# A change to a kernel

A Trainium2 kernel in Tile for eight cores. Each change is traced through the code before it is run; then its result is given, and at the end why.

## The inputs

From the reference program:

~~~python
D_MODEL = 1024
BATCH = 1
SEQ = 2048
DEPTH = 1
CHUNK = 64
POOL_WIDTH = D_MODEL // 2
POOL_GROUPS = 4
POOL_GROUP_DIM = POOL_WIDTH // POOL_GROUPS
POOL_WINDOWS = (2, 4, 8, 16)
CONV_WIDTH = D_MODEL // 2
CONV_K = 31
D_FF = 4 * D_MODEL
IN_COLS = POOL_WIDTH + 2 * CONV_WIDTH + 2 * D_MODEL
EPS = 1e-6
kernel_name = "hybrid_pool_conformer_conv_gated_block"
_drawn_inputs = setup_float32
def setup_float32(seed: int = 0) -> dict:
    key = jax.random.key(0)
    ks = jax.random.split(key, 20)
    L, D = DEPTH, D_MODEL
    nrm = lambda k, shape, fan_in: jax.random.normal(k, shape, jnp.float32) * (fan_in ** -0.5)
    gain = lambda k, shape: 1.0 + 0.05 * jax.random.normal(k, shape, jnp.float32)
    return {
        "x": jax.random.normal(ks[0], (BATCH, SEQ, D), jnp.float32),
        "norm_mix_pre": gain(ks[1], (L, D)),
        "w_in": nrm(ks[2], (L, D, IN_COLS), D),
        "pool_w": nrm(ks[3], (L, POOL_GROUPS, POOL_GROUP_DIM, POOL_GROUP_DIM), POOL_GROUP_DIM),
        "pool_scale": gain(ks[4], (L, POOL_WIDTH)),
        "w_pool_out": nrm(ks[5], (L, POOL_WIDTH, D), POOL_WIDTH),
        "conv_w": nrm(ks[6], (L, CONV_K, CONV_WIDTH), CONV_K),
        "conv_b": 0.02 * jax.random.normal(ks[7], (L, CONV_WIDTH), jnp.float32),
        "conv_ln_g": gain(ks[8], (L, CONV_WIDTH)),
        "conv_ln_b": 0.02 * jax.random.normal(ks[9], (L, CONV_WIDTH), jnp.float32),
        "w_conv_out": nrm(ks[10], (L, CONV_WIDTH, D), CONV_WIDTH),
        "w_o": nrm(ks[11], (L, D, D), D),
        "norm_mix_post": gain(ks[12], (L, D)),
        "norm_mlp_pre": gain(ks[13], (L, D)),
        "w_up": nrm(ks[14], (L, D, D_FF), D),
        "w_down": nrm(ks[15], (L, D_FF, D), D_FF),
        "norm_mlp_post": gain(ks[16], (L, D)),
    }
def setup_float32(seed=0):
    import zlib
    import numpy as np
    out = dict(_drawn_inputs(seed))
    spreads = {}
    factors = {'conv_b': 3.583, 'conv_ln_b': 6.818}
    for name, (base, spread) in spreads.items():
        noise = np.random.default_rng([zlib.crc32(name.encode()), seed]).standard_normal(out[name].shape)
        drawn = base * np.exp(spread * noise) if base else spread * noise
        out[name] = __import__('jax').numpy.asarray(drawn.astype(out[name].dtype))
    for name, factor in factors.items():
        out[name] = (out[name] * factor).astype(out[name].dtype)
    return out
def setup_inputs():
    return {k: jnp.asarray(v).astype(jnp.bfloat16) for k, v in setup_float32(0).items()}
~~~

## The kernel

This version passes the check below. Lines that stand in the diff are not repeated here, as marked.

~~~python
# ... lines 1 to 3 stand in the diff
BF = mybir.dt.bfloat16
F32 = mybir.dt.float32
ACT = mybir.ActivationFunctionType
ALU = mybir.AluOpType
D = 1024
S = 2048
R = 256
H = 32
# ... lines 12 to 26 stand in the diff
    out = outs[0]
    x = ins["x"]
    pid_s = nc.sync.partition_id()
# ... lines 30 to 46 stand in the diff
        def seq(name, shape, dt_):
            n = mybir.dt.size(dt_)
            for d_ in shape[1:]:
                n *= d_
            t = at(name, shape, dt_, eoff[0])
            eoff[0] += (n + 31) // 32 * 32
# ... lines 53 to 77 stand in the diff
            nc.sync.dma_start(out=t[:], in_=src)
            return t
# ... lines 80 to 143 stand in the diff
        v = seq("v", [128, 4, RH], BF)
# ... lines 145 to 175 stand in the diff
            wn = 2 << g
            tmp = sp.tile([128, 16], F32, name="ptmp")
            nc.gpsimd.tensor_tensor(tmp[:], cur[:, H:H + 16], cst[:, 1 + g * 16:17 + g * 16], ALU.mult)
# ... lines 179 to 313 stand in the diff
                inc = cc.remote_dma_broadcast_einops(every[:], res[:, rt, :], remote_sem=recv, repeat="R p f -> S p R f")
                cc.wait_inc(recv, inc, acquire=[every[:]])
            o = out[0, :, :].rearrange("(r t p) f -> t p r f", r=8, t=2)
            nc.sync.dma_start(out=o[rt], in_=every[:])
~~~

## The check

Each version is built for the chip and then run in the instruction-level simulator with its race detector on. The run must end, and the outputs must be finite and agree with the reference within bounds. A version can fail by a data race, a semaphore race, a deadlock, NaN or inf, wrong values, a read of memory that it has not written, or a refusal by the build. The simulator fills memory that was never written with NaN and refuses most reads of bytes that still belong to an earlier tile. Tile gives a tile its slot at its first write; tiles of one tag take their slots in the order in which the code first writes them, while other ready work may be reordered; a deadlock over slots is found when the kernel is built. The race detector takes semaphore waits and drains, with what follows from them, as order. Queue order serves between TensorE's matmuls and transposes, except in the row-tile case below; on another engine it does not order a compute instruction's write after an earlier compute instruction's read, whatever the distance. It also counts as data races, when nothing orders them, two engines on one PSUM bank and 32-partition quadrant, reads included; two matmuls from different row tiles of one tiling mode into one bank and quadrant; and two Pool instructions in which different Q7 cores both read or both write the same 16 partitions, the cores being counted from each operand's start partition. A wait on an engine's compute instruction covers its earlier compute instructions. Most reads of SBUF or PSUM bytes last written under another tensor's name are refused, padding included.

## Change 1, to the kernel above

~~~diff
--- before.py
+++ after.py
@@ -1,3 +1,4 @@
+import contextlib
 import numpy as np
 import concourse.bass as bass
 from concourse import mybir
@@ -12,15 +13,18 @@
 RH = R + H
 FF = 4096
 EPS = 1e-6
+KB = 1024
+VW = 284
 def input_shard_spec():
     return {}
 def _consts():
-    t = np.zeros((8, 128, 65), np.float32)
+    t = np.zeros((8, 128, 97), np.float32)
     for c in range(8):
         t[c, :, 0] = 0.0 if c == 0 else 1.0
         for g, w in enumerate((2, 4, 8, 16)):
             for i in range(16):
                 t[c, :, 1 + g * 16 + i] = 1.0 / min(c * R + i + 1, w)
+        t[c, :, 65:97] = np.tile(np.eye(32, dtype=np.float32), (4, 1))
     return t
 def kernel(tc, ins, outs):
     nc = tc.nc
@@ -30,17 +34,12 @@
     pid_a = nc.scalar.partition_id()
     cst_d = nc.inline_tensor(_consts(), name="cst_tab")
     idn_d = nc.inline_tensor(np.eye(128, dtype=np.float32), name="idn_tab")
-    import contextlib
     with contextlib.ExitStack() as ctx:
         cp = ctx.enter_context(tc.sbuf_pool(name="cp", bufs=1))
         sp = ctx.enter_context(tc.sbuf_pool(name="sp", bufs=2))
-        KB = 1024
         A0, B0, C0, D0, E0 = 0, 56 * KB, 72 * KB, 88 * KB, 136 * KB
         offs = {}
         def at(name, shape, dt_, off):
-            n = 1
-            for d_ in shape[1:]:
-                n *= d_
             offs[name] = off
             return cp.tile(shape, dt_, name=name, tag=name, offset=off)
         eoff = [E0]
@@ -53,25 +52,21 @@
             return t
         ps = ctx.enter_context(tc.psum_pool(name="ps", bufs=4))
         pn = ctx.enter_context(tc.psum_pool(name="pn", bufs=2))
+        def pst(name, dt_=F32):
+            return ps.tile([128, 512], dt_, name=name, tag="mm")
         xa = seq("xa", [128, 2, D], BF)
         xh = seq("xh", [H, D], BF)
+        cst = seq("cst", [128, 97], F32)
+        idf = seq("idf", [128, 128], F32)
+        idb = seq("idb", [128, 128], BF)
+        g1r = seq("g1r", [8, 128], BF)
+        nc.gpsimd.dma_start(out=idf[:], in_=idn_d[:, :])
         nc.sync.dma_start(out=xa[:, 0, :], in_=x[0, bass.ds(pid_s * R, 128), :])
-        nc.scalar.dma_start(out=xh[:], in_=x[0, bass.ds((pid_a * R + (S - H)) % S, H), :])
-        nc.sync.dma_start(out=xa[:, 1, :], in_=x[0, bass.ds(pid_s * R + 128, 128), :])
-        cst = seq("cst", [128, 65], F32)
+        nc.scalar.dma_start(out=xa[:, 1, :], in_=x[0, bass.ds(pid_a * R + 128, 128), :])
+        nc.gpsimd.dma_start(out=g1r[:], in_=ins["norm_mix_pre"][0, :].rearrange("(r p) -> r p", p=128))
+        nc.sync.dma_start(out=xh[:], in_=x[0, bass.ds((pid_s * R + (S - H)) % S, H), :])
         nc.scalar.dma_start(out=cst[:], in_=cst_d[bass.ds(pid_a, 1), :, :].rearrange("o p f -> (o p) f"))
-        idf = seq("idf", [128, 128], F32)
-        nc.gpsimd.dma_start(out=idf[:], in_=idn_d[:, :])
-        idb = seq("idb", [128, 128], BF)
-        nc.vector.tensor_copy(idb[:], idf[:])
-        vrow = seq("vrow", [32, 128], BF)
-        for nm, r0, n in (("norm_mix_pre", 0, 8), ("norm_mlp_pre", 8, 8), ("pool_scale", 16, 4),
-                          ("conv_b", 20, 4), ("conv_ln_g", 24, 4), ("conv_ln_b", 28, 4)):
-            nc.gpsimd.dma_start(out=vrow[r0:r0 + n, :], in_=ins[nm][0, :].rearrange("(r p) -> r p", p=128))
-        cwr = seq("cwr", [124, 128], BF)
-        nc.gpsimd.dma_start(out=cwr[:], in_=ins["conv_w"][0, :, :].rearrange("k (c p) -> (k c) p", p=128))
-        pw = seq("pw", [128, 4, 128], BF)
-        nc.gpsimd.dma_start(out=pw[:], in_=ins["pool_w"][0, :, :, :].rearrange("g c d -> c g d"))
+        nc.scalar.preload_act_table(ACT.Sigmoid)
         w_in = ins["w_in"][0, :, :].rearrange("(k p) n -> p k n", p=128)
         def wload(src, k, n, nm, off):
             t = at(nm, [128, k, n], BF, off)
@@ -80,64 +75,96 @@
         glu_w = []
         for c in range(2):
             t = at(f"wglu{c}", [128, 8, 2, 256], BF, A0 + 8 * KB * c)
-            for h in range(2):
+            for h in (1, 0):
                 nc.sync.dma_start(out=t[:, :, h, :], in_=w_in[:, :, 512 + h * 512 + c * 256: 512 + h * 512 + c * 256 + 256])
             glu_w.append(t)
+        cwr = seq("cwr", [128, 4, 32], BF)
+        nc.gpsimd.memset(cwr[:], 0.0)
+        cw = ins["conv_w"]
+        nc.gpsimd.dma_start(out=cwr[0:16, 1:4, :], in_=cw[0, 0:3, :].rearrange("j (G c) -> G j c", c=32))
+        for q in range(1, 8):
+            nc.gpsimd.dma_start(out=cwr[16 * q:16 * q + 16, :, :], in_=cw[0, 4 * q - 1:4 * q + 3, :].rearrange("j (G c) -> G j c", c=32))
+        vrow = seq("vrow", [24, 128], BF)
+        for nm, r0, n in (("pool_scale", 0, 4), ("conv_b", 4, 4), ("conv_ln_g", 8, 4), ("conv_ln_b", 12, 4), ("norm_mlp_pre", 16, 8)):
+            nc.scalar.dma_start(out=vrow[r0:r0 + n, :], in_=ins[nm][0, :].rearrange("(r p) -> r p", p=128))
         wpool = wload(w_in[:, :, 0:512], 8, 512, "wpool", A0 + 16 * KB)
-        wg = [wload(w_in[:, :, 1536 + 512 * i: 1536 + 512 * (i + 1)], 8, 512, f"wg{i}", A0 + (24 + 8 * i) * KB) for i in range(4)]
+        pw = seq("pw", [128, 4, 128], BF)
+        wg = [wload(w_in[:, :, 1536 + 512 * i: 1536 + 512 * (i + 1)], 8, 512, f"wg{i}", A0 + (24 + 8 * i) * KB) for i in range(2)]
+        nc.scalar.dma_start(out=pw[:], in_=ins["pool_w"][0, :, :, :].rearrange("g c d -> c g d"))
+        wg += [wload(w_in[:, :, 1536 + 512 * i: 1536 + 512 * (i + 1)], 8, 512, f"wg{i}", A0 + (24 + 8 * i) * KB) for i in range(2, 4)]
         wpo = wload(ins["w_pool_out"][0, :, :].rearrange("(k p) n -> p k n", p=128), 4, 1024, "wpo", B0)
         wco = wload(ins["w_conv_out"][0, :, :].rearrange("(k p) n -> p k n", p=128), 4, 1024, "wco", B0 + 8 * KB)
         w_o = ins["w_o"][0, :, :].rearrange("(k p) n -> p k n", p=128)
         wo = [wload(w_o[:, 4 * i:4 * i + 4, :], 4, 1024, f"wo{i}", C0 + 8 * KB * i) for i in range(2)]
         w_up = ins["w_up"][0, :, :].rearrange("(k p) n -> p k n", p=128)
-        wup = [wload(w_up[:, :, 512 * i:512 * (i + 1)], 8, 512, f"wup{i}", D0 + 8 * KB * i if i < 6 else A0 + 8 * KB * (i - 6)) for i in range(2)]
+        def load_up(i):
+            off = D0 + 8 * KB * i if i < 6 else A0 + 8 * KB * (i - 6)
+            return wload(w_up[:, :, 512 * i:512 * (i + 1)], 8, 512, f"wup{i}", off)
+        wup = [load_up(i) for i in range(5)]
         gpost = seq("gpost", [128, D], BF)
         nc.gpsimd.dma_start(out=gpost[:], in_=ins["norm_mix_post"][0:1, :].to_broadcast([128, D]))
         gmlp = seq("gmlp", [128, D], BF)
         nc.gpsimd.dma_start(out=gmlp[:], in_=ins["norm_mlp_post"][0:1, :].to_broadcast([128, D]))
-        mhalf = seq("mhalf", [128, 2], F32)
-        nc.gpsimd.memset(mhalf[:], -0.5)
         ones = seq("ones", [128, 128], BF)
-        nc.gpsimd.memset(ones[:], 1.0)
-        vT = seq("vT", [128, 32], F32)
-        pt = ps.tile([128, 512], BF, name="pt", tag="mm")
-        nc.tensor.transpose(pt[:, :32], vrow[:], idb[:32, :32])
-        nc.vector.tensor_copy(vT[:], pt[:, :32])
-        cwT = seq("cwT", [128, 124], F32)
-        pt2 = ps.tile([128, 512], BF, name="pt2", tag="mm")
-        nc.tensor.transpose(pt2[:, :124], cwr[:], idb[:124, :124])
-        nc.vector.tensor_copy(cwT[:], pt2[:, :124])
-        def rstd_of(ss, n, nm, np_=128, w=1):
-            ms = sp.tile([128, 2], F32, name=nm + "_ms", tag="ms")
-            nc.vector.tensor_scalar(ms[:np_, :w], ss, 1.0 / n, EPS, ALU.mult, ALU.add)
-            rs = sp.tile([128, 2], F32, name=nm + "_rs", tag="rs")
-            nc.gpsimd.tensor_tensor(rs[:np_, :w], ms[:np_, :w], mhalf[:np_, :w], ALU.pow)
+        nc.vector.memset(ones[:], 1.0)
+        mhalf = seq("mhalf", [128, 256], F32)
+        nc.vector.memset(mhalf[:], -0.5)
+        onf = seq("onf", [128, 128], F32)
+        nc.vector.memset(onf[:], 1.0)
+        warm = at("warm", [128, 512], BF, B0)
+        nc.vector.memset(warm[:], 0.0)
+        nc.vector.tensor_copy(idb[:], idf[:])
+        pw0 = pst("pwarm")
+        for i in range(14):
+            nc.tensor.matmul(pw0[:], lhsT=ones[:], rhs=warm[:], start=True, stop=True)
+        def pow_half(dst, src, w):
+            nc.gpsimd.tensor_tensor(dst, src, mhalf[:src.shape[0], :w], ALU.pow)
+        def small(nm):
+            return sp.tile([128, 1], F32, name=nm, tag=nm)
+        hT = seq("hT", [128, 8, RH], BF)
+        dgs = [seq(f"dg{i}", [128, 128], BF) for i in range(3)]
+        g1T = seq("g1T", [128, 8], F32)
+        ptg = pst("ptg", BF)
+        nc.tensor.transpose(ptg[:, :8], g1r[:], idb[:8, :8])
+        ss = [small(f"ss{i}") for i in range(4)]
+        junk = sp.tile([128, D], BF, name="junk", tag="junk", bufs=1)
+        nc.scalar.activation(junk[:], xa[:, 1, :], ACT.Square, accum_out=ss[1][:])
+        junk = sp.tile([128, D], BF, name="junk", tag="junk", bufs=1)
+        nc.vector.tensor_tensor_reduce(junk[:], xa[:, 0, :], xa[:, 0, :], 1.0, 0.0, ALU.mult, ALU.add, ss[0][:])
+        junk = sp.tile([128, D], BF, name="junk", tag="junk", bufs=1)
+        nc.scalar.activation(junk[:H, :512], xh[:, 512:], ACT.Square, accum_out=ss[3][:H, :])
+        def diag_of(i, n):
+            ms = small(f"ms{i}")
+            nc.vector.tensor_scalar(ms[:n, :], ss[i][:n, :], 1.0 / D, EPS, ALU.mult, ALU.add)
+            rs = small(f"rs{i}")
+            pow_half(rs[:n, :], ms[:n, :], 1)
             return rs
-        hT = seq("hT", [128, 8, RH], BF)
-        parts = [(xh[:, :], H, 0), (xa[:, 0, :], 128, H), (xa[:, 1, :], 128, H + 128)]
-        diags = []
-        for i, (xt, n, c0) in enumerate(parts):
-            ss = sp.tile([128, 1], F32, name=f"ss{i}")
-            junk = sp.tile([128, D], BF, name=f"junk{i}", tag="junk", bufs=1)
-            if i == 1:
-                nc.vector.tensor_tensor_reduce(junk[:n, :], xt, xt, 1.0, 0.0, ALU.mult, ALU.add, ss[:n, :])
+        rs0 = diag_of(0, 128)
+        nc.vector.tensor_scalar(dgs[0][:], idb[:], rs0[:], None, ALU.mult)
+        rs1 = diag_of(1, 128)
+        nc.vector.tensor_scalar(dgs[1][:], idb[:], rs1[:], None, ALU.mult)
+        junk = sp.tile([128, D], BF, name="junk", tag="junk", bufs=1)
+        nc.vector.tensor_tensor_reduce(junk[:H, :512], xh[:, :512], xh[:, :512], 1.0, 0.0, ALU.mult, ALU.add, ss[2][:H, :])
+        nc.vector.tensor_tensor(ss[2][:H, :], ss[2][:H, :], ss[3][:H, :], ALU.add)
+        rs2_ = diag_of(2, H)
+        nc.vector.tensor_scalar(dgs[2][:H, :H], idb[:H, :H], rs2_[:H, :], cst[:H, 0:1], ALU.mult, ALU.mult)
+        nc.vector.tensor_copy(g1T[:], ptg[:, :8])
+        pTs = []
+        for k in range(8):
+            if k % 4 == 0:
+                pTa = pn.tile([128, D], F32, name="pTa", tag="nat")
+                pTs += [pTa[:, 0:512], pTa[:, 512:1024]]
+            elif k % 4 > 1:
+                pTs.append(pst("pT")[:])
+        for k in range(8):
+            for i in (0, 1):
+                nc.tensor.matmul(pTs[k][:, H + 128 * i:H + 128 * i + 128], lhsT=xa[:, i, k * 128:(k + 1) * 128], rhs=dgs[i][:], start=True, stop=True)
+        for k in range(8):
+            nc.tensor.matmul(pTs[k][:, 0:H], lhsT=xh[:, k * 128:(k + 1) * 128], rhs=dgs[2][:H, :H], start=True, stop=True)
+            if k % 2 == 0:
+                nc.vector.tensor_scalar(hT[:, k, :], pTs[k][:, :RH], g1T[:, k:k + 1], None, ALU.mult)
             else:
-                nc.scalar.activation(junk[:n, :], xt, ACT.Square, accum_out=ss[:n, :])
-            rs = rstd_of(ss[:n, :], D, f"n1_{i}", n)
-            dg = seq(f"dg{i}", [128, 128], BF)
-            if i == 0:
-                nc.vector.tensor_scalar(dg[:n, :n], idb[:n, :n], rs[:n, 0:1], cst[:n, 0:1], ALU.mult, ALU.mult)
-            else:
-                nc.vector.tensor_scalar(dg[:n, :n], idb[:n, :n], rs[:n, 0:1], None, ALU.mult)
-            diags.append(dg)
-        for k in range(8):
-            p = ps.tile([128, 512], F32, name="pT", tag="mm")
-            for i, (xt, n, c0) in enumerate(parts):
-                nc.tensor.matmul(p[:, c0:c0 + n], lhsT=xt[:, k * 128:(k + 1) * 128], rhs=diags[i][:n, :n], start=True, stop=True)
-            if k % 2 == 0:
-                nc.vector.tensor_scalar(hT[:, k, :], p[:, :RH], vT[:, k:k + 1], None, ALU.mult)
-            else:
-                nc.scalar.activation(hT[:, k, :], p[:, :RH], ACT.Copy, scale=vT[:, k:k + 1])
+                nc.scalar.activation(hT[:, k, :], pTs[k][:, :RH], ACT.Copy, scale=g1T[:, k:k + 1])
         def mm(p, w, rhs, nk):
             for k in range(nk):
                 nc.tensor.matmul(p, lhsT=w(k), rhs=rhs(k), start=(k == 0), stop=(k == nk - 1))
@@ -145,31 +172,48 @@
         for ct in range(4):
             w = glu_w[ct // 2]
             cs = slice((ct % 2) * 128, (ct % 2) * 128 + 128)
-            pg = ps.tile([128, 512], F32, name="pg", tag="mm")
+            pg = pst("pg")
             mm(pg[:, :RH], lambda k: w[:, k, 1, cs], lambda k: hT[:, k, :], 8)
-            sg = sp.tile([128, RH], BF, name="sg")
+            sg = sp.tile([128, RH], BF, name="sg", tag="bh", bufs=4)
             nc.scalar.activation(sg[:], pg[:, :RH], ACT.Sigmoid)
-            pa = ps.tile([128, 512], F32, name="pa", tag="mm")
+            pa = pst("pa")
             mm(pa[:, :RH], lambda k: w[:, k, 0, cs], lambda k: hT[:, k, :], 8)
             nc.vector.tensor_tensor(v[:, ct, :], pa[:, :RH], sg[:], ALU.mult)
-        dgs = [at(f"dgs{i}", [128, 31, 128], BF, D0 + (16 + 8 * i) * KB) for i in range(4)]
-        for ct in range(4):
-            for k in range(31):
-                j = k * 4 + ct
-                if k % 2:
-                    nc.gpsimd.tensor_scalar(dgs[ct][:, k, :], idb[:], cwT[:, j:j + 1], None, ALU.mult)
+        vT = seq("vT", [128, 24], F32)
+        pt = pst("pt", BF)
+        nc.tensor.transpose(pt[:, :24], vrow[:], idb[:24, :24])
+        nc.tensor.transpose(pt[:, 128:256], cwr[:].rearrange("p j c -> p (j c)"), idb[:])
+        nc.vector.tensor_copy(vT[:], pt[:, :24])
+        wq = seq("wq", [128, 128], BF)
+        nc.vector.tensor_copy(wq[:], pt[:, 128:256])
+        msk = seq("msk", [128, 32], BF)
+        nc.vector.tensor_copy(msk[:], cst[:, 65:97])
+        vs = seq("vs", [128, 4, R], BF)
+        V = seq("V", [128, 4, 4, VW], BF)
+        sga = seq("sga", [128, 8, R], BF)
+        sgb = seq("sgb", [128, 8, R], BF)
+        wst = at("wst", [128, 128, 32], BF, D0 + 40 * KB)
+        for h in range(4):
+            hs = slice(32 * h, 32 * h + 32)
+            nc.gpsimd.tensor_tensor(wst[:, hs, :], msk[:, None, :].to_broadcast([128, 32, 32]),
+                                    wq[:, hs, None].to_broadcast([128, 32, 32]), ALU.mult)
+        for g in range(4):
+            for j in range(4):
+                o_, i_ = V[32 * j:32 * j + 32, g, :, :], v[32 * g:32 * g + 32, :, 1 + j:1 + j + VW]
+                if j == 3:
+                    nc.scalar.copy(o_, i_)
                 else:
-                    nc.vector.tensor_scalar(dgs[ct][:, k, :], idb[:], cwT[:, j:j + 1], None, ALU.mult)
+                    nc.vector.tensor_copy(o_, i_)
         pooled = seq("pooled", [128, 4, R], BF)
         for g in range(4):
-            pu = ps.tile([128, 512], F32, name="pu", tag="mm")
+            pu = pst("pu")
             mm(pu[:, :RH], lambda k: wpool[:, k, g * 128:(g + 1) * 128], lambda k: hT[:, k, :], 8)
-            u = sp.tile([128, RH], F32, name="u")
+            u = sp.tile([128, RH], F32, name="u", tag="f1k", bufs=6)
             nc.scalar.copy(u[:], pu[:, :RH])
             cur, lo = u, 0
             for j in range(g + 1):
                 sh = 1 << j
-                nxt = sp.tile([128, RH], F32, name=f"ws{j}", tag="ws")
+                nxt = sp.tile([128, RH], F32, name=f"ws{j}", tag="f1k", bufs=6)
                 lo += sh
                 nc.gpsimd.tensor_tensor(nxt[:, lo:], cur[:, lo:], cur[:, lo - sh:RH - sh], ALU.add)
                 cur = nxt
@@ -179,135 +223,178 @@
             nc.gpsimd.tensor_tensor(pooled[:, g, 0:16], tmp[:], u[:, H:H + 16], ALU.subtract)
             nc.vector.scalar_tensor_tensor(pooled[:, g, 16:], cur[:, H + 16:], 1.0 / wn, u[:, H + 16:], ALU.mult, ALU.subtract)
         mixed = seq("mixed", [128, 4, R], BF)
-        vc = seq("vc", [128, 4, R], F32)
         vcb = seq("vcb", [128, 4, R], BF)
         vsq = seq("vsq", [128, 4, R], BF)
-        sga = seq("sga", [128, 8, R], BF)
-        sgb = seq("sgb", [128, 8, R], BF)
         def gates(dst, half, ts):
             for t in ts:
-                pgt = ps.tile([128, 512], F32, name="pgt", tag="mm")
+                pgt = pst("pgt")
                 w = wg[half * 2 + t // 4]
                 mm(pgt[:, :R], lambda k: w[:, k, (t % 4) * 128:(t % 4) * 128 + 128], lambda k: hT[:, k, H:], 8)
                 nc.scalar.activation(dst[:, t, :], pgt[:, :R], ACT.Sigmoid)
         gates(sga, 0, range(8))
         for ct in range(4):
-            pc = ps.tile([128, 512], F32, name="pc", tag="mm")
-            for k in range(31):
-                nc.tensor.matmul(pc[:, :R], lhsT=dgs[ct][:, k, :], rhs=v[:, ct, 2 + k:2 + k + R], start=(k == 0), stop=(k == 30))
-            nc.vector.tensor_scalar(vc[:, ct, :], pc[:, :R], vT[:, 20 + ct:21 + ct], None, ALU.add)
-            nc.vector.tensor_copy(vcb[:, ct, :], vc[:, ct, :])
-            nc.scalar.activation(vsq[:, ct, :], vc[:, ct, :], ACT.Square)
+            pc = pst("pc")
+            for q in range(8):
+                for g in range(4):
+                    nc.tensor.matmul(pc[32 * g:32 * g + 32, :R], lhsT=wst[:, q * 16 + ct * 4 + g, :], rhs=V[:, g, ct, 4 * q:4 * q + R],
+                                     start=(q == 0), stop=(q == 7), tile_position=(0, 32 * g))
+            nc.scalar.activation(vsq[:, ct, :], pc[:, :R], ACT.Square, bias=vT[:, 4 + ct:5 + ct])
+            nc.vector.tensor_scalar(vcb[:, ct, :], pc[:, :R], vT[:, 4 + ct:5 + ct], None, ALU.add)
         for g in range(4):
-            pm = ps.tile([128, 512], F32, name="pm", tag="mm")
+            pm = pst("pm")
             nc.tensor.matmul(pm[:, :R], lhsT=pw[:, g, :], rhs=pooled[:, g, :], start=True, stop=True)
-            nc.scalar.activation(mixed[:, g, :], pm[:, :R], ACT.Copy, scale=vT[:, 16 + g:17 + g])
-        mA = seq("mA", [128, 8, R], BF)
-        for t in range(8):
-            pA = ps.tile([128, 512], F32, name="pA", tag="mm")
-            mm(pA[:, :R], lambda k: wpo[:, k, t * 128:(t + 1) * 128], lambda k: mixed[:, k, :], 4)
-            nc.vector.tensor_tensor(mA[:, t, :], pA[:, :R], sga[:, t, :], ALU.mult)
-        wup += [wload(w_up[:, :, 512 * i:512 * (i + 1)], 8, 512, f"wup{i}", D0 + 8 * KB * i if i < 6 else A0 + 8 * KB * (i - 6)) for i in range(2, 8)]
-        st = ps.tile([128, 512], F32, name="st", tag="mm")
-        for rt in range(2):
-            rs_ = slice(rt * 128, rt * 128 + 128)
-            for ct in range(4):
-                nc.tensor.matmul(st[:, rt:rt + 1], lhsT=vcb[:, ct, rs_], rhs=ones[:, 0:1], start=(ct == 0), stop=(ct == 3))
-            for ct in range(4):
-                nc.tensor.matmul(st[:, 2 + rt:3 + rt], lhsT=vsq[:, ct, rs_], rhs=ones[:, 0:1], start=(ct == 0), stop=(ct == 3))
+            nc.scalar.activation(mixed[:, g, :], pm[:, :R], ACT.Copy, scale=vT[:, g:g + 1])
+        st = pst("st")
+        for ct in range(4):
+            nc.tensor.matmul(st[:, 0:R], lhsT=ones[:], rhs=vcb[:, ct, :], start=(ct == 0), stop=(ct == 3))
+        for ct in range(4):
+            nc.tensor.matmul(st[:, R:2 * R], lhsT=ones[:], rhs=vsq[:, ct, :], start=(ct == 0), stop=(ct == 3))
+        mu = seq("mu", [128, R], F32)
+        lrs = seq("lrs", [128, R], F32)
+        var = sp.tile([128, R], F32, name="var", tag="f1k", bufs=6)
+        nc.scalar.activation(var[:], st[:, 0:R], ACT.Square, scale=1.0 / 512)
+        nc.vector.tensor_scalar(mu[:], st[:, 0:R], 1.0 / 512, None, ALU.mult)
+        nc.vector.scalar_tensor_tensor(var[:], st[:, R:2 * R], 1.0 / 512, var[:], ALU.mult, ALU.subtract)
+        nc.vector.tensor_scalar(var[:], var[:], 0.0, EPS, ALU.max, ALU.add)
+        pow_half(lrs[:], var[:], R)
         gates(sgb, 1, range(8))
-        mu = seq("mu", [128, 2], F32)
-        nc.vector.tensor_scalar(mu[:], st[:, 0:2], 1.0 / 512, None, ALU.mult)
-        mu2 = seq("mu2", [128, 2], F32)
-        nc.vector.tensor_tensor(mu2[:], mu[:], mu[:], ALU.mult)
-        var = seq("var", [128, 2], F32)
-        nc.vector.scalar_tensor_tensor(var[:], st[:, 2:4], 1.0 / 512, mu2[:], ALU.mult, ALU.subtract)
-        nc.vector.tensor_scalar(var[:], var[:], 0.0, EPS, ALU.max, ALU.add)
-        lrs = seq("lrs", [128, 2], F32)
-        nc.gpsimd.tensor_tensor(lrs[:], var[:], mhalf[:], ALU.pow)
-        lmr = seq("lmr", [128, 2], F32)
-        nc.vector.tensor_tensor(lmr[:], mu[:], lrs[:], ALU.mult)
-        onf = seq("onf", [128, 128], F32)
-        nc.gpsimd.memset(onf[:], 1.0)
-        pb = ps.tile([128, 512], F32, name="pb", tag="mm")
-        bc = seq("bc", [128, 512], F32)
-        for q, src in ((0, lrs), (1, lmr)):
-            for rt in range(2):
-                df = sp.tile([128, 128], F32, name="df")
-                nc.vector.tensor_scalar(df[:], idf[:], src[:, rt:rt + 1], None, ALU.mult)
-                nc.tensor.matmul(pb[:, q * 256 + rt * 128: q * 256 + rt * 128 + 128], lhsT=onf[:], rhs=df[:], start=True, stop=True)
-        nc.vector.tensor_copy(bc[:], pb[:])
-        vs = seq("vs", [128, 4, R], BF)
-        for ct in range(4):
-            t1 = sp.tile([128, R], F32, name="ln1", tag="ln")
-            t2 = t3 = t1
-            nc.vector.tensor_tensor(t1[:], vc[:, ct, :], bc[:, 0:256], ALU.mult)
-            nc.vector.tensor_tensor(t2[:], t1[:], bc[:, 256:512], ALU.subtract)
-            nc.vector.tensor_scalar(t3[:], t2[:], vT[:, 24 + ct:25 + ct], vT[:, 28 + ct:29 + ct], ALU.mult, ALU.add)
-            t4 = sp.tile([128, R], BF, name="ln4")
-            nc.scalar.activation(t4[:], t3[:], ACT.Sigmoid)
-            nc.vector.tensor_tensor(vs[:, ct, :], t3[:], t4[:], ALU.mult)
+        cen = []
+        for ct in range(4):
+            t1 = sp.tile([128, R], F32, name="cen", tag="f1k", bufs=6)
+            nc.vector.tensor_tensor(t1[:], vcb[:, ct, :], mu[:], ALU.subtract)
+            cen.append(t1)
+        for ct in range(4):
+            yl = sp.tile([128, R], BF, name="yl", tag="bh", bufs=4)
+            nc.vector.tensor_tensor(yl[:], cen[ct][:], lrs[:], ALU.mult)
+            t4 = sp.tile([128, R], BF, name="ln4", tag="bh", bufs=4)
+            nc.scalar.activation(t4[:], yl[:], ACT.Sigmoid, scale=vT[:, 8 + ct:9 + ct], bias=vT[:, 12 + ct:13 + ct])
+            nc.vector.tensor_scalar(yl[:], yl[:], vT[:, 8 + ct:9 + ct], vT[:, 12 + ct:13 + ct], ALU.mult, ALU.add)
+            nc.vector.tensor_tensor(vs[:, ct, :], yl[:], t4[:], ALU.mult)
+        wup += [load_up(i) for i in range(5, 8)]
         mg = seq("mg", [128, 8, R], BF)
         for t in range(8):
-            pB = ps.tile([128, 512], F32, name="pB", tag="mm")
+            pA = pst("pA")
+            mm(pA[:, :R], lambda k: wpo[:, k, t * 128:(t + 1) * 128], lambda k: mixed[:, k, :], 4)
+            nc.vector.tensor_tensor(mg[:, t, :], pA[:, :R], sga[:, t, :], ALU.mult)
+        for t in range(8):
+            pB = pst("pB")
             mm(pB[:, :R], lambda k: wco[:, k, t * 128:(t + 1) * 128], lambda k: vs[:, k, :], 4)
-            t5 = sp.tile([128, R], BF, name="mb")
+            t5 = sp.tile([128, R], BF, name="mb", tag="bh", bufs=4)
             nc.vector.tensor_tensor(t5[:], pB[:, :R], sgb[:, t, :], ALU.mult)
-            nc.vector.tensor_tensor(mg[:, t, :], t5[:], mA[:, t, :], ALU.add)
-        x1 = at("x1", [128, 2, D], F32, offs["vc"])
+            nc.vector.tensor_tensor(mg[:, t, :], t5[:], mg[:, t, :], ALU.add)
+        w_dn = ins["w_down"][0, :, :].rearrange("(k p) n -> p k n", p=128)
+        wdn = [wload(w_dn[:, 4 * i:4 * i + 4, :], 4, 1024, f"wdn{i}", [A0 + 16 * KB, A0 + 24 * KB, A0 + 32 * KB, A0 + 40 * KB, A0 + 48 * KB, B0, B0 + 8 * KB][i]) for i in range(7)]
+        x1 = at("x1", [128, 2, D], F32, offs["pooled"])
+        x1b = at("x1b", [128, 2, D], BF, offs["v"])
         h2T = at("h2T", [128, 8, R], BF, offs["hT"])
-        for rt in range(2):
+        bc2 = seq("bc2", [128, R], F32)
+        ups = at("ups", [128, 32, R], BF, offs["V"])
+        rs_o = [None, None]
+        def mean_sq(sa, sb, nm):
+            ms = small(nm)
+            nc.vector.tensor_scalar(sa[:], sa[:], 1.0 / D, EPS, ALU.mult, ALU.add)
+            nc.vector.tensor_scalar(ms[:], sb[:], 1.0 / D, sa[:], ALU.mult, ALU.add)
+            rs = sp.tile([128, 1], F32, name=nm + "r", tag=nm + "r")
+            pow_half(rs[:], ms[:], 1)
+            return rs
+        def oproj(rt):
             po = pn.tile([128, D], F32, name="po", tag="nat")
-            for h in range(2):
+            sq = [small("ssa"), small("ssb")]
+            for h in range(2):
+                hs = slice(h * 512, h * 512 + 512)
                 for k in range(8):
-                    nc.tensor.matmul(po[:, h * 512:(h + 1) * 512], lhsT=mg[:, k, rt * 128:(rt + 1) * 128],
-                                     rhs=wo[k // 4][:, k % 4, h * 512:(h + 1) * 512], start=(k == 0), stop=(k == 7))
-            ss = sp.tile([128, 1], F32, name="sso")
-            junk = sp.tile([128, D], BF, name="junko", tag="junk", bufs=1)
-            nc.scalar.activation(junk[:], po[:], ACT.Square, accum_out=ss[:])
-            rs = rstd_of(ss[:], D, "n2")
-            nc.vector.scalar_tensor_tensor(x1[:, rt, :], po[:], rs[:, 0:1], gpost[:], ALU.mult, ALU.mult)
-            nc.gpsimd.tensor_tensor(x1[:, rt, :], x1[:, rt, :], xa[:, rt, :], ALU.add)
-            ss2 = sp.tile([128, 1], F32, name="ss2")
-            junk = sp.tile([128, D], BF, name="junkp", tag="junk", bufs=1)
-            nc.scalar.activation(junk[:], x1[:, rt, :], ACT.Square, accum_out=ss2[:])
-            rs2 = rstd_of(ss2[:], D, "n3")
-            h2 = sp.tile([128, D], BF, name="h2")
-            nc.vector.tensor_scalar(h2[:], x1[:, rt, :], rs2[:, 0:1], None, ALU.mult)
-            for k2 in range(2):
+                    nc.tensor.matmul(po[:, hs], lhsT=mg[:, k, rt * 128:(rt + 1) * 128], rhs=wo[k // 4][:, k % 4, hs], start=(k == 0), stop=(k == 7))
+                jk = sp.tile([128, D], BF, name="junk", tag="junk", bufs=1)
+                nc.scalar.activation(jk[:, :512], po[:, hs], ACT.Square, accum_out=sq[h][:])
+                nc.vector.tensor_tensor(x1[:, rt, hs], po[:, hs], gpost[:, hs], ALU.mult)
+            rs_o[rt] = mean_sq(sq[0], sq[1], f"mso{rt}")
+            for h in range(2):
+                hs = slice(h * 512, h * 512 + 512)
+                nc.vector.scalar_tensor_tensor(x1b[:, rt, hs], x1[:, rt, hs], rs_o[rt][:], xa[:, rt, hs], ALU.mult, ALU.add)
+        def trans(rt):
+            for h in range(2):
                 p = ps.tile([128, 4, 128], BF, name="p2T", tag="mm")
                 for k in range(4):
-                    nc.tensor.transpose(p[:, k, :], h2[:, (k2 * 4 + k) * 128:(k2 * 4 + k + 1) * 128], idb[:])
-                for k in range(4):
-                    kk = k2 * 4 + k
-                    if k % 2:
-                        nc.scalar.activation(h2T[:, kk, rt * 128:(rt + 1) * 128], p[:, k, :], ACT.Copy, scale=vT[:, 8 + kk:9 + kk])
-                    else:
-                        nc.vector.tensor_scalar(h2T[:, kk, rt * 128:(rt + 1) * 128], p[:, k, :], vT[:, 8 + kk:9 + kk], None, ALU.mult)
-        w_dn = ins["w_down"][0, :, :].rearrange("(k p) n -> p k n", p=128)
-        wdn = [wload(w_dn[:, 4 * i:4 * i + 4, :], 4, 1024, f"wdn{i}", [A0 + 16 * KB, A0 + 24 * KB, A0 + 32 * KB, A0 + 40 * KB, A0 + 48 * KB, B0, B0 + 8 * KB, C0][i]) for i in range(8)]
-        ups = [at(f"up{i}", [128, 16, R], BF, offs["sga"] + 8 * KB * i) for i in range(2)]
-        for f in range(32):
-            pf = ps.tile([128, 512], F32, name="pf", tag="mm")
+                    nc.tensor.transpose(p[:, k, :], x1b[:, rt, (h * 4 + k) * 128:(h * 4 + k + 1) * 128], idb[:])
+                if h == 0:
+                    nc.vector.tensor_tensor(h2T[:, 0:4, rt * 128:(rt + 1) * 128], p[:], vT[:, 16:20, None].to_broadcast([128, 4, 128]), ALU.mult)
+                else:
+                    for k in range(4, 8):
+                        nc.scalar.activation(h2T[:, k, rt * 128:(rt + 1) * 128], p[:, k - 4, :], ACT.Copy, scale=vT[:, 16 + k:17 + k])
+        def norm2(rt):
+            jk = sp.tile([128, D], BF, name="junk", tag="junk", bufs=1)
+            s2 = small("s2")
+            nc.scalar.activation(jk[:], x1b[:, rt, :], ACT.Square, accum_out=s2[:])
+            m2 = small("m2")
+            nc.vector.tensor_scalar(m2[:], s2[:], 1.0 / D, EPS, ALU.mult, ALU.add)
+            r2 = small("r2")
+            pow_half(r2[:], m2[:], 1)
+            df = sp.tile([128, 128], F32, name="df")
+            nc.vector.tensor_scalar(df[:], idf[:], r2[:], None, ALU.mult)
+            return df
+        def bcast2(rt, df):
+            pb = pst("pb")
+            nc.tensor.matmul(pb[:, :128], lhsT=onf[:], rhs=df[:], start=True, stop=True)
+            nc.vector.tensor_copy(bc2[:, rt * 128:(rt + 1) * 128], pb[:, :128])
+        def up_mm(p, f, rs_):
             w = wup[f // 4]
-            mm(pf[:, :R], lambda k: w[:, k, (f % 4) * 128:(f % 4) * 128 + 128], lambda k: h2T[:, k, :], 8)
-            rl = sp.tile([128, R], F32, name="rl", tag="ln")
-            nc.scalar.activation(rl[:], pf[:, :R], ACT.Relu)
-            nc.vector.tensor_tensor(ups[f // 16][:, f % 16, :], rl[:], rl[:], ALU.mult)
-        res = at("res", [128, 2, D], BF, offs["pooled"])
+            mm(p, lambda k: w[:, k, (f % 4) * 128:(f % 4) * 128 + 128], lambda k: h2T[:, k, rs_], 8)
+        def up_half(rt):
+            pu8 = pn.tile([128, D], F32, name="pu8", tag="nat")
+            return pu8
+        def up_half_mm(rt, pu8, fs):
+            for f in fs:
+                up_mm(pu8[:, f * 128:(f + 1) * 128], f, slice(rt * 128, rt * 128 + 128))
+        def up_half_evac(rt, pu8):
+            for h in range(2):
+                t = at(f"rl8{rt}{h}", [128, 4, 128], F32, offs["mg"] + 2 * KB * h)
+                nc.vector.scalar_tensor_tensor(t[:], pu8[:, h * 512:(h + 1) * 512].rearrange("p (f r) -> p f r", f=4), 0.0,
+                                               bc2[:, None, rt * 128:(rt + 1) * 128].to_broadcast([128, 4, 128]), ALU.max, ALU.mult)
+                nc.scalar.activation(ups[:, h * 4:h * 4 + 4, rt * 128:(rt + 1) * 128], t[:], ACT.Square)
+        oproj(0)
+        oproj(1)
+        trans(0)
+        df0 = norm2(0)
+        u0 = up_half(0)
+        up_half_mm(0, u0, range(0, 6))
+        bcast2(0, df0)
+        up_half_mm(0, u0, range(6, 8))
+        trans(1)
+        up_half_evac(0, u0)
+        df1 = norm2(1)
+        u1 = up_half(1)
+        up_half_mm(1, u1, range(0, 6))
+        bcast2(1, df1)
+        up_half_mm(1, u1, range(6, 8))
+        up_half_evac(1, u1)
+        wdn.append(wload(w_dn[:, 28:32, :], 4, 1024, "wdn7", C0))
+        for f in range(8, 32):
+            pf = pst("pf")
+            up_mm(pf[:, :R], f, slice(0, R))
+            rl = sp.tile([128, R], F32, name="rl", tag="f1k", bufs=6)
+            nc.vector.scalar_tensor_tensor(rl[:], pf[:, :R], 0.0, bc2[:], ALU.max, ALU.mult)
+            nc.scalar.activation(ups[:, f, :], rl[:], ACT.Square)
+            if f in (12, 16):
+                rt = (f - 12) // 4
+                nc.vector.scalar_tensor_tensor(x1[:, rt, :], x1[:, rt, :], rs_o[rt][:], xa[:, rt, :], ALU.mult, ALU.add)
+        assert eoff[0] <= 208 * KB - 15 * KB, eoff[0] / KB
+        res = at("res", [128, 2, D], BF, offs["mg"])
         everys = [at(f"every{i}", [128, 8, D], BF, D0 + 16 * KB * i) for i in range(2)]
         for rt in range(2):
             pd = pn.tile([128, D], F32, name="pd", tag="nat")
-            for k in range(32):
-                for h in range(2):
-                    nc.tensor.matmul(pd[:, h * 512:(h + 1) * 512], lhsT=ups[k // 16][:, k % 16, rt * 128:(rt + 1) * 128],
-                                     rhs=wdn[k // 4][:, k % 4, h * 512:(h + 1) * 512], start=(k == 0), stop=(k == 31))
-            ss = sp.tile([128, 1], F32, name="ssd")
-            junk = sp.tile([128, D], BF, name="junkd", tag="junk", bufs=1)
-            nc.scalar.activation(junk[:], pd[:], ACT.Square, accum_out=ss[:])
-            rs = rstd_of(ss[:], D, "n4")
-            nc.vector.scalar_tensor_tensor(pd[:], pd[:], rs[:, 0:1], gmlp[:], ALU.mult, ALU.mult)
-            nc.vector.tensor_tensor(res[:, rt, :], pd[:], x1[:, rt, :], ALU.add)
+            sq = [small("ssa"), small("ssb")]
+            fg = at(f"fg{rt}", [128, D], F32, offs["hT"])
+            for h in range(2):
+                hs = slice(h * 512, h * 512 + 512)
+                for k in range(32):
+                    nc.tensor.matmul(pd[:, hs], lhsT=ups[:, k, rt * 128:(rt + 1) * 128], rhs=wdn[k // 4][:, k % 4, hs], start=(k == 0), stop=(k == 31))
+                jk = sp.tile([128, D], BF, name="junk", tag="junk", bufs=1)
+                nc.scalar.activation(jk[:, :512], pd[:, hs], ACT.Square, accum_out=sq[h][:])
+                nc.vector.tensor_tensor(fg[:, hs], pd[:, hs], gmlp[:, hs], ALU.mult)
+            rs = mean_sq(sq[0], sq[1], f"msd{rt}")
+            for h in range(2):
+                hs = slice(h * 512, h * 512 + 512)
+                nc.vector.scalar_tensor_tensor(res[:, rt, hs], fg[:, hs], rs[:], x1[:, rt, hs], ALU.mult, ALU.add)
             every = everys[rt]
             with tc.collective(replica_groups=[list(range(8))], shared_outs=[every[:]], sems=1) as cc:
                 (recv,) = cc.sems
~~~

### Trace

1. The hunks in order.
 - Head: `KB`, `VW = 284`, and table columns 65:97 holding `eye(32)` four times.
 - Loads: `cst` is widened to 97, `g1r` is new, and `cwr` becomes [128,4,32] with eight DMAs. `vrow` has 24 rows. `load_up` runs for 0..4 early, and `warm` sits at B0.
 - Norm 1: `ss`, `dgs`, and eight `pTs` over tags "mm" and "nat".
 - GLU and conv set-up: `vT` is now allocated right after `v`, then `wq`, `msk`, `vs`, `V`, `sga`, `sgb`, and `wst` at D0+40 KB.
 - Conv: 32-column tiles through `tile_position`. The layer norm statistics come from a ones matmul.
 - Tail: `x1` at `offs["pooled"]`, `x1b` at `offs["v"]`, `h2T` and `fg` at `offs["hT"]`, `ups` at `offs["V"]`, `res` and `rl8..` at `offs["mg"]`, then the split up-projection.

2. Conv indices. `V[32*j+c, g, ct, t] = v[32*g+c, ct, 1+j+t]`.
 - The last source column is 1+3+284 = 288 = RH, so the read stays in bounds. The matmul's last column is 4*7+256 = 284 = VW.
 - The tap is v index 1+j+4q+t, and the old one was 2+k+t, so k = 4q+j-1.
 - For q=0, `cwr[0:16, 1:4]` takes taps 0..2 and j=0 stays at the memset zero. For q=3 the taps are 11..14, and for q=7 they are 27..30. That is all 31 taps.
 - Row 16q+G with G = 4ct+g matches `wst[:, q * 16 + ct * 4 + g, :]`. The arithmetic closes.

3. Is the conv's PSUM use legal? Four column tiles write partitions 32g..32g+31 of one bank with `start=(q == 0)`. The Trainium skill's PSUM page says that `first_mm` clears bits over the bank times the quadrants written, so group g=1 does not clear the bits of g=0. All four use K=128 at row 0, so no row tiles differ. The step closes.

4. PSUM slots in norm 1. Tag "mm" has 4 slots, taken by `pw0`, `ptg`, then `pT` for k=2, 3, 6, 7. The third and fourth `pT` reuse slots released by the warm-up matmuls and by `tensor_copy(g1T[:], ptg[:, :8])`. That copy needs only the transpose of `g1r`. Tag "nat" has two slots for the two `pTa`. The banks total 4 + 2*2 = 8. No cycle arises.

5. `warm` at B0 shares bytes with `wpo`, whose DMA stands earlier in the code. Could `warm` wait for `wpo`'s release, which comes only after the `pA` matmuls? These are different tags, so the slot goes to whichever first write is scheduled first.
 - The memset is the fourth DVE instruction and has no input.
 - The `wpo` load is the twelfth DMA on the sync queue, after `xa`, `xh`, four GLU halves, `wpool` and four `wg`.
 - If the load were scheduled first, `pw0` would wait on `pA`, which is later in its own tag. That would be a deadlock, but it depends on the schedule. It stays possible, not certain.

6. Tag "f1k", 6 slots. For g=3 there are `u` and four `ws`, with at most three live at once. Later come `var` and four `cen`, five in all, and `var` is freed by `pow_half(lrs[:], var[:], R)`. Tag "bh", 4 slots: each `yl`/`ln4` pair is consumed by the `vs` write. These close.

7. Overlays in the E region, in bytes per partition.
 - `x1` is 2*1024*4 = 8192. From `pooled` on, the `seq` calls are `pooled` 2048, `mixed` 2048, `vcb` 2048 and `vsq` 2048, exactly 8192. All four are last read before `oproj` needs `mg`. This closes.
 - `ups` is 32*256*2 = 16384. From `V` on: 16*284*2 = 9088, plus `sga` 4096 and `sgb` 4096, makes 17280. `V` is last read by the conv matmuls, `sga` and `sgb` by the `mg` work. This closes.
 - `h2T` is 4096 and `fg` 4096, inside `hT` of 8*288*2 = 4608. This closes.

8. `x1b = at("x1b", [128, 2, D], BF, offs["v"])` is 2*1024*2 = 4096 bytes.
 - `v` is [128, 4, 288] BF, which is 2304 bytes, already a multiple of 32.
 - The next `seq` call after `v` is `vT = seq("vT", [128, 24], F32)`. The hunk runs from the GLU loop straight to it.
 - With `v` starting at 0: `v` 0..2304, `vT` 2304..2400, `wq` 2400..2656, `msk` 2656..2720, `vs` 2720..4768.
 - So `x1b` covers all of `v`, `vT`, `wq` and `msk`, and 1376 bytes of `vs`.

9. Which of those are dead when `x1b` is first written, in `oproj(0)`? `v` is last read by the copies into `V`. `wq` and `msk` are last read by the `wst` products. `vs` is last read by the `pB` matmuls, which precede `mg`. Those four close.

10. Is `vT` dead by then? In the layer norm its columns 8..15 are read earlier. But `trans` reads `vT[:, 16:20, None].to_broadcast([128, 4, 128])` for h=0 and `scale=vT[:, 16 + k:17 + k]` for k=4..7. These are the `norm_mlp_pre` gains, rows 16..23 of `vrow`. No other copy of them exists: `g1T` holds `norm_mix_pre`. So `vT` stays live until `trans(1)`.

11. The resulting order. The first write of `x1b` is `nc.vector.scalar_tensor_tensor(x1b[:, rt, hs], ...)` in `oproj(0)`. It needs bytes 2304..2400, so it needs `vT`'s release, and that release depends on every accessor of `vT`.
 - The reads in `trans(0)` multiply `p`, and `p` comes from `nc.tensor.transpose(p[:, k, :], x1b[:, rt, ...], idb[:])`, which needs `x1b` written.
 - So `x1b` waits on `vT`'s release, the release waits on `trans`, and `trans` waits on `x1b`.
 - Reordering cannot break this, because each link is a data or slot dependency.
 - Could `x1b` take its bytes before `vT`? No: `x1b` depends on `mg`, which depends on `vs`, computed from `vT` columns 8..15.

12. Without that wait, the `rt=0` write, columns 0..2047 in bytes, would miss `vT`. The `rt=1` write, bytes 2048..4096, would overwrite it before `trans(0)`, and the read would then be of another tile's bytes. Slots are given per tile, so the cycle is the one met.

13. Remaining places. `rl8` reuses `mg` after both `oproj` calls. `wdn7` at C0 follows the last `wo` read. `everys` cover D0..D0+32 KB, `wup0`..`wup3`, read only for f<16. `wst` at D0+40 KB is last read by the conv, before `load_up(5)`. These close.

14. Ranking. The overlay of `x1b` on the live `vT` is certain on every schedule. The `warm`/`wpo` overlay is only possible, and would fail in the same way. The forecast is a slot deadlock found while the kernel is built. A refused read of `vT` is the alternative only if overlaid tiles were not made to wait.

Verdict before the run: it deadlocks (chance of passing: 4 in 100).

### Result

The version deadlocked.

~~~text
concourse.bass_interp.DeadlockException: Deadlock detected!
Tile warm_185 (needed by I-186, InstMemset from kernel.py::115) is waiting for a slot of tag 'warm' (without tag= or offset=, a tile's tag is its name) of pool 'cp' (bufs=1); live tiles on the bytes of that tag's free slots: wpo_157.
Tile every0_1532 (needed by I-1616, InstRemoteDMABroadcastHostgenTriggerAnt from kernel.py::399) is waiting for a slot of tag 'every0' (without tag= or offset=, a tile's tag is its name) of pool 'cp' (bufs=1); live tiles on the bytes of that tag's free slots: wup0_165, wup1_167.
Tile wup6_843 (needed by I-844, InstDMACopy from kernel.py::73) is waiting for a slot of tag 'wup6' (without tag= or offset=, a tile's tag is its name) of pool 'cp' (bufs=1); live tiles on the bytes of that tag's free slots: wglu0_123.
Tile wup7_845 (needed by I-846, InstDMACopy from kernel.py::73) is waiting for a slot of tag 'wup7' (without tag= or offset=, a tile's tag is its name) of pool 'cp' (bufs=1); live tiles on the bytes of that tag's free slots: wglu1_126.
Tile wdn0_960 (needed by I-961, InstDMACopy from kernel.py::73) is waiting for a slot of tag 'wdn0' (without tag= or offset=, a tile's tag is its name) of pool 'cp' (bufs=1); live tiles on the bytes of that tag's free slots: wpool_145.
Tile wdn1_962 (needed by I-963, InstDMACopy from kernel.py::73) is waiting for a slot of tag 'wdn1' (without tag= or offset=, a tile's tag is its name) of pool 'cp' (bufs=1); live tiles on the bytes of that tag's free slots: wg0_148.
Tile wdn2_964 (needed by I-965, InstDMACopy from kernel.py::73) is waiting for a slot of tag 'wdn2' (without tag= or offset=, a tile's tag is its name) of pool 'cp' (bufs=1); live tiles on the bytes of that tag's free slots: wg1_150.
Tile wdn3_966 (needed by I-967, InstDMACopy from kernel.py::73) is waiting for a slot of tag 'wdn3' (without tag= or offset=, a tile's tag is its name) of pool 'cp' (bufs=1); live tiles on the bytes of that tag's free slots: wg2_153.
[cut]
~~~

## Trying a fix

Step 5 found this fault, but it is certain: Tile keeps overlapping first writes in program order, so `warm_185` (I-186) waits for live `wpo_157`. The cut message prints no `x1b`; steps 8 to 11 give that second cycle. `warm` needs bytes first written later, `vT` a place outside `x1b`.

~~~diff
--- before.py
+++ after.py
@@ -112,5 +112,5 @@
         onf = seq("onf", [128, 128], F32)
         nc.vector.memset(onf[:], 1.0)
-        warm = at("warm", [128, 512], BF, B0)
+        warm = at("warm", [128, 512], BF, D0 + 40 * KB)
         nc.vector.memset(warm[:], 0.0)
         nc.vector.tensor_copy(idb[:], idf[:])
@@ -125,4 +125,5 @@
         dgs = [seq(f"dg{i}", [128, 128], BF) for i in range(3)]
         g1T = seq("g1T", [128, 8], F32)
+        vT = seq("vT", [128, 24], F32)
         ptg = pst("ptg", BF)
         nc.tensor.transpose(ptg[:, :8], g1r[:], idb[:8, :8])
@@ -180,5 +181,4 @@
             mm(pa[:, :RH], lambda k: w[:, k, 0, cs], lambda k: hT[:, k, :], 8)
             nc.vector.tensor_tensor(v[:, ct, :], pa[:, :RH], sg[:], ALU.mult)
-        vT = seq("vT", [128, 24], F32)
         pt = pst("pt", BF)
         nc.tensor.transpose(pt[:, :24], vrow[:], idb[:24, :24])
~~~

At D0+40 KB the later tiles are `wst` and then `wup5`, so `warm` waits for nothing and `wst` waits only for the warm-up matmuls. With `vT` ahead of `v`, the 4096 bytes of `x1b` cover `v`, `wq`, `msk` and part of `vs`, all last read before `oproj`. The E total stays 57824 of 58368 bytes. The main risk is a race or a wrong value in the large rewrite that the deadlock hid. Chance of passing: 85 in 100.

The patched version passed the check.

The pass confirms that the two moves together give a version that builds and keeps its order and values in the simulator; it was not run on a chip. The patch cures the fault for the check and keeps the whole change. Its cost is one wait: the first write of `wst` comes after the warm-up matmuls. No run tested either hunk alone, so the `vT` cycle rests on the code. No other place needs mending.

## Why change 1 failed

Among tiles placed by offset that overlap, Tile keeps the first writes in program order, and each waits for the last use of the earlier tiles on its bytes. That rule is settled from the tools' source and decides both overlays. Being in different tags frees neither of them. So `warm` waits for the `pA` matmuls, the last readers of `wpo`. The `pA` tiles share the tag "mm" with `pw0` and are first written after it, and the matmuls into `pw0` read `warm`; that closes the cycle.

Before the change there was no `warm`, and the one later tile laid over the bytes of `wpo`, `wdn5`, was a load whose code stood after the `pA` matmuls. `vT` stood early in the E region, outside every overlay, and no tile was laid over `v`.

On a chip. The build stops while the instructions are being ordered, so no program exists and nothing reaches a chip.

The trace in hindsight. Steps 8 to 12 and the ranking put the `x1b`/`vT` overlay first, while the message names `warm` and `wpo`. Step 5 had that cycle, down to the twelfth sync DMA, but its rule was wrong: "the slot goes to whichever first write is scheduled first". Program order fixes it, so "possible, not certain" understated the fault, and step 14 repeated this. The kind of failure forecast, a slot deadlock found at the build, is the one that came. The `vT` arithmetic recounts: 2304..2400 lies inside 0..4096. The patched version has neither overlay, and the runs leave the `vT` cycle untested alone.

To carry over. When a scratch tile is laid by fixed offset over a weight buffer whose load stands earlier in the code, check whether releasing that weight needs work that itself waits on the scratch. For every overlay by offset, also sum the `seq` sizes from its start and list each covered tile's last reader.
